# A change to a kernel

A Trainium2 kernel in raw Bass. Each change is traced through the code before it is run; then its result is given, and at the end why.

## The inputs

From the reference program:

~~~python
D_MODEL = 2048
BATCH = 1
SEQ = 256
DEPTH = 1
MLA_HEADS = 8
MLA_Q_RANK = 512
MLA_KV_RANK = 256
MLA_NOPE_DIM = 128
MLA_ROPE_DIM = 64
MLA_V_DIM = 128
MLA_QK_DIM = MLA_NOPE_DIM + MLA_ROPE_DIM
MLA_Q_BLOCK = 128
MOBA_HEADS = 8
MOBA_HEAD_DIM = 128
MOBA_BLOCK = 256
MOBA_TOPK = 3
MOBA_Q_CHUNK = 32
MLA_WIDTH = MLA_HEADS * MLA_V_DIM
MOBA_WIDTH = MOBA_HEADS * MOBA_HEAD_DIM
MIX_WIDTH = MLA_WIDTH + MOBA_WIDTH
IN_SPLITS = (MLA_Q_RANK, MLA_KV_RANK, MLA_ROPE_DIM, MOBA_WIDTH, MOBA_WIDTH, MOBA_WIDTH)
IN_PROJ_DIM = sum(IN_SPLITS)
FFN_DIM = 5632
ROPE_THETA = 10000.0
NORM_EPS = 1e-6
NEG_INF = -1e30
kernel_name = "hymba_mla_moba_macaron_block"
_drawn_inputs = setup_inputs
def setup_inputs(seed: int = 0) -> dict:
    key = jax.random.key(seed)
    ks = jax.random.split(key, 24)
    def w(k, fan_in, fan_out):
        return jax.random.normal(k, (DEPTH, fan_in, fan_out), jnp.float32) * fan_in ** -0.5
    def g(k, n):
        return 1.0 + 0.02 * jax.random.normal(k, (DEPTH, n), jnp.float32)
    return {
        "x": jax.random.normal(ks[0], (BATCH, SEQ, D_MODEL), jnp.float32),
        "ffn1_pre_g": g(ks[1], D_MODEL),
        "ffn1_w_gate": w(ks[2], D_MODEL, FFN_DIM),
        "ffn1_w_up": w(ks[3], D_MODEL, FFN_DIM),
        "ffn1_w_down": w(ks[4], FFN_DIM, D_MODEL),
        "ffn1_post_g": g(ks[5], D_MODEL),
        "mix_pre_g": g(ks[6], D_MODEL),
        "w_in": w(ks[7], D_MODEL, IN_PROJ_DIM),
        "mla_q_norm_g": g(ks[8], MLA_Q_RANK),
        "mla_kv_norm_g": g(ks[9], MLA_KV_RANK),
        "mla_w_uq": w(ks[10], MLA_Q_RANK, MLA_HEADS * MLA_QK_DIM),
        "mla_w_ukv": w(ks[11], MLA_KV_RANK, MLA_HEADS * (MLA_NOPE_DIM + MLA_V_DIM)),
        "mla_out_g": g(ks[12], MLA_WIDTH),
        "moba_out_g": g(ks[13], MOBA_WIDTH),
        "w_out": w(ks[14], MIX_WIDTH, D_MODEL),
        "mix_post_g": g(ks[15], D_MODEL),
        "ffn2_pre_g": g(ks[16], D_MODEL),
        "ffn2_w_gate": w(ks[17], D_MODEL, FFN_DIM),
        "ffn2_w_up": w(ks[18], D_MODEL, FFN_DIM),
        "ffn2_w_down": w(ks[19], FFN_DIM, D_MODEL),
        "ffn2_post_g": g(ks[20], D_MODEL),
    }
def setup_inputs(seed=0):
    import zlib
    import numpy as np
    out = dict(_drawn_inputs(seed))
    spreads = {}
    factors = {'ffn1_pre_g': 3.056,
     'ffn1_post_g': 4.423,
     'mla_q_norm_g': 6.387,
     'mla_kv_norm_g': 4.056,
     'mla_out_g': 22.667,
     'moba_out_g': 21.73,
     'mix_post_g': 10.629,
     'ffn2_pre_g': 19.875,
     'ffn2_post_g': 35.069}
    for name, (base, spread) in spreads.items():
        noise = np.random.default_rng([zlib.crc32(name.encode()), seed]).standard_normal(out[name].shape)
        drawn = base * np.exp(spread * noise) if base else spread * noise
        out[name] = __import__('jax').numpy.asarray(drawn.astype(out[name].dtype))
    for name, factor in factors.items():
        out[name] = (out[name] * factor).astype(out[name].dtype)
    return out
~~~

## The kernel

This version passes the check below. Parts that the changes do not touch are left out, as marked.

~~~python
from collections import namedtuple
from contextlib import ExitStack
import numpy as np
import concourse.bass as bass
from concourse import mybir
P = 128
TILES = 2
TOKENS = P * TILES
D = 2048
DC = D // P
FFN = 5632
FB = 256
N_FB = FFN // FB
FC = FFN // P
HEADS = 8
HD = 128
ROPE = 64
Q_RANK, KV_RANK = 512, 256
QC, KVC = Q_RANK // P, KV_RANK // P
BANK = 512
RAW = 4
PIECE = 2048
# ... lines 23 to 30 left out
GU1 = 0
# ... lines 32 to 38 left out
PIECES = DOWN2 + FC
# ... lines 40 to 57 left out
MOBA_TAB, MLA_TAB = 3 * HD // 2, 3 * ROPE // 2
# ... lines 59 to 64 left out
Piece = namedtuple("Piece", "index slot fills split")
def piece(first, i=0, step=0):
    return Piece(first + step * i, first % RAW, first // RAW + (step // RAW) * i, first % 2)
def build_layer(nc, x, xT_in, stream, gains, post_gains, rope, out):
    ctx = ExitStack()
    with ctx:
        def sb(name, shape, dt=F32, stack=ctx):
            return stack.enter_context(nc.sbuf_tensor(name, shape, dt))
        def sem(name):
            return ctx.enter_context(nc.semaphore(name))
        rows = sb("rows", [P, TILES, D])
        raw = sb("raw", [P, RAW, PIECE])
        w_hi = sb("w_hi", [P, 2, PIECE], F32R)
        w_lo = sb("w_lo", [P, 2, PIECE], F32R)
        gain_row = sb("gain_row", [P, D])
        ident = sb("ident", [P, P])
        mask = sb("mask", [P, 2 * P])
        gain = sb("gain", [P, G_ROWS])
        tab = sb("tab", [P, TILES, MOBA_TAB + MLA_TAB])
# ... lines 84 to 89 left out
        shift = sb("shift", [P, 2, TILES])
        total = sb("total", [P, 2, TILES])
        rtotal = sb("rtotal", [P, 2, TILES])
        with ExitStack() as s:
            act_hi = sb("act_hi", [P, DC, TOKENS], F32R, s)
# ... lines 95 to 101 stand in the diff
        with ExitStack() as s:
            mix_hi = sb("mix_hi", [P, DC // 2, TOKENS], F32R, s)
            mix_lo = sb("mix_lo", [P, DC // 2, TOKENS], F32R, s)
# ... lines 105 to 114 stand in the diff
            hid = sb("hid", [P, TILES, FB], F32, s)
        with ExitStack() as s:
            sb("junk_at", [P, 2, 2, 2, TOKENS], F32, s)
            junk = sb("junk", [P, D], BF16, s)
        lat_hi = sb("lat_hi", [P, QC + KVC, TOKENS], F32R)
        lat_lo = sb("lat_lo", [P, QC + KVC, TOKENS], F32R)
        with ExitStack() as s:
            xT = sb("xT", [P, DC, TOKENS], F32, s)
        with ExitStack() as s:
            scaled = sb("scaled", [P, TILES, D], F32, s)
        with ExitStack() as s:
            lat = sb("lat", [P, TILES, Q_RANK + KV_RANK + ROPE], F32, s)
        masked = sb("masked", [P, 2, 3 * P])
        probsT = sb("probsT", [P, 2, 3 * P])
        sb("lat_pad", [P, 128])
# ... lines 130 to 136 stand in the diff
        rows_landed = [sem(f"rows_landed{t}") for t in range(TILES)]
        gains_landed = sem("gains_landed")
        tab_landed = sem("tab_landed")
        gain_row_landed = sem("gain_row_landed")
        raw_landed = [sem(f"raw_landed{s}") for s in range(RAW)]
# ... lines 142 to 145 left out
        hi_ready = sem("hi_ready")
        lo_ready = sem("lo_ready")
# ... lines 148 to 158 left out
        taken = sem("taken")
        turned = sem("turned")
        kept = sem("kept")
        tab_scaled = sem("tab_scaled")
        rot_step = sem("rot_step")
# ... lines 164 to 173 stand in the diff
        shifted = sem("shifted")
        probs_ready = sem("probs_ready")
        probs_turned = sem("probs_turned")
        probs_kept = sem("probs_kept")
        head_ready = sem("head_ready")
# ... lines 179 to 184 left out
        def result(block, t):
            return banks[:, 2 * (block % 2) + t, :]
        def tile_of(t):
            return slice(t * P, (t + 1) * P)
        def quarter(k):
            return slice(k * BANK, (k + 1) * BANK)
        def down_banks(half, t):
            return ((6, 0), (2, 4))[half][t]
        def turn_at(turn, k, j):
            bank = ((0, 6, 4, 6) if turn == 2 else (6, 4, 6, 4))[k] + j // 2
            return banks[:, bank, (j % 2) * TOKENS:(j % 2 + 1) * TOKENS]
        def act_split(turn, c):
            if turn == 2 and c < DC // 2:
                return mix_hi[:, c, :], mix_lo[:, c, :]
            return act_hi[:, c, :], act_lo[:, c, :]
        def turned_chunk(turn, c):
            return xT[:, c, :] if turn == 0 else turn_at(turn, c // 4, c % 4)
# ... lines 202 to 205 left out
        def _(sp):
            def raw_free(pc):
                if not (isinstance(pc.index, int) and pc.index < RAW):
                    sp.wait_ge(lo_ready, pc.index - RAW + 1)
            def load(pc, width=PIECE):
                raw_free(pc)
                sp.dma_start(raw[:, pc.slot, 0:width], stream[bass.ds(pc.index, 1), :, 0:width]
                             .rearrange("o p n -> (o p) n")).then_inc(raw_landed[pc.slot], 16)
            def load_from(first, end):
                with sp.Fori(0, (end - first) // RAW) as i:
                    for n in range(RAW):
                        load(piece(first + n, i, RAW))
# ... lines 218 to 230 stand in the diff
                if n - RAW < TILES:
                    sp.dma_start(rows[:, n - RAW, :], x_dram[:, n - RAW, :]).then_inc(rows_landed[n - RAW], 16)
            sp.dma_start(gain_row[:, :], post_gains[0, :].partition_broadcast(P)).then_inc(gain_row_landed, 16)
            sp.dma_start(tab[:, :, :], rope.rearrange("(t p) n -> p t n", p=P)).then_inc(tab_landed, 16)
            load_from(2 * RAW, IN + 4)
# ... lines 236 to 247 left out
            for t in range(TILES):
                for k in range(4):
                    sp.wait_ge(rows_ready, 24 + 4 * t + k + 1)
                    sp.dma_start(out_dram[:, t, quarter(k)], rows[:, t, quarter(k)]).then_inc(stored, 16)
            sp.wait_ge(stored, 16 * 4 * TILES)
        @block.gpsimd
        def _(pool):
            nc.gpsimd.memset(mask[:, :], 0.0).then_inc(mask_cleared, 1)
            nc.gpsimd.memset(ident[:, :], 0.0)
            nc.gpsimd.memset(minus_half[:, :], -0.5).then_inc(zeroed, 1)
            pool.wait_ge(zeroed, 1)
            nc.gpsimd.affine_select(out=ident[:, :], in_=ident[:, :], compare_op=ALU.not_equal, fill=1.0,
# ... lines 260 to 264 left out
            def step(ins):
                ins.then_inc(var_ready, 1)
# ... lines 267 to 289 left out
            inverse_rms(R_MOBA, 1, HEADS * HD, 1.0, col=0)
            inverse_rms(R_MLA, 1, HEADS * HD, 1.0, col=1)
# ... lines 292 to 295 left out
        def _(act):
            def take_high(pc, width=PIECE):
                act.wait_ge(raw_landed[pc.slot], 16 * (pc.fills + 1))
                if not (isinstance(pc.index, int) and pc.index < 2):
                    act.wait_ge(piece_used, pc.index - 1)
                nc.scalar.activation(w_hi[:, pc.split, 0:width], raw[:, pc.slot, 0:width], ACT.Copy)\
                  .then_inc(hi_ready, 1)
            def turn_high(turn, k, chunks=range(4)):
                if turn:
                    act.wait_ge(quad_turned, 4 * (turn - 1) + k + 1)
                elif k:
                    act.wait_ge(xT_landed[k - 1], 16)
                for j in chunks:
                    c = 4 * k + j
                    nc.scalar.activation(act_split(turn, c)[0], turned_chunk(turn, c), ACT.Copy,
                                         scale=gain[:, DC * turn + c:DC * turn + c + 1]).then_inc(act_hi_ready, 1)
# ... lines 312 to 318 left out
            def gate(stage, b, parity):
                first, job = (B_GU1, R_PRE1) if stage == GU1 else (B_GU2, R_PRE2)
                if not (isinstance(b, int) and b == 0):
# ... lines 322 to 324 left out
                                         scale=rs[:, job, t:t + 1]).then_inc(silu_ready, 1)
            def keep_hidden(stage, b):
                first = T_GU1 if stage == GU1 else T_GU2
                act.wait_ge(turned, first + b + 1)
                nc.scalar.copy(hidT[:, bass.ds(2 * b, 2), :],
# ... lines 330 to 350 stand in the diff
                    take_high(piece(stage + 3))
                turn_high(turn, 3)
                if turn == 0:
                    for t in range(TILES):
                        take_high(piece(stage + 3 + t))
                        act.wait_ge(rows_landed[t], 16)
                        square(rows[:, t, :], junk[:, :], t, 0)
                    take_high(piece(stage + 5))
                else:
                    for t in range(TILES):
                        square(rows[:, t, :], junk[:, :], t, 0)
                    take_high(piece(stage + 4))
                    take_high(piece(stage + 5))
                act.wait_ge(rs_ready, rs_of(R_PRE1 if stage == GU1 else R_PRE2))
                gate(stage, 0, 0)
                take_high(piece(stage + 6))
                take_high(piece(stage + 7))
                keep_hidden(stage, 0)
                with act.Fori(0, (N_FB - 2) // 2) as n:
                    for e in range(2):
                        for i in range(4):
                            take_high(piece(stage + 8 + 4 * e + i, n, 8))
# ... lines 373 to 375 left out
            def take_high_down(pc, n):
                act.wait_ge(raw_landed[pc.slot], 16 * (pc.fills + 1))
                act.wait_ge(piece_used, pc.index - 1)
                nc.scalar.activation(w_hi[:, pc.split, :], raw[:, pc.slot, :], ACT.Copy).then_inc(hi_ready, 1)
                nc.scalar.copy(hid_split[:, pc.split, 0], hidT[:, bass.ds(2 * n, 2), :]).then_inc(hid_hi_ready, 1)
            def square_down(stage, half):
                done = (half + 1) * HALF
                for t in range(TILES):
# ... lines 384 to 387 left out
                    b = down_banks(half, t)
                    square(banks[:, b:b + 2, :].rearrange("p b n -> p (b n)"), junk[:, 0:D // 2], t, half)
# ... lines 390 to 403 left out
            def keep_qk(j):
                act.wait_ge(turned, T_QK + 1 + j)
                for t in range(TILES):
                    ins = nc.scalar.copy(qkT[:, bass.ds(4 * j, 4), tile_of(t)],
                                         banks[:, 4 + t, :].rearrange("p (h n) -> p h n", h=4))
                ins.then_inc(kept, 1)
            def latent_high(first, chunks, bank, g):
                for c in range(chunks):
                    nc.scalar.activation(lat_hi[:, first + c, :],
                                         banks[:, bank + c // 2, (c % 2) * TOKENS:(c % 2 + 1) * TOKENS],
                                         ACT.Copy, scale=gain[:, g + c:g + c + 1]).then_inc(lat_hi_ready, 1)
            def square_latent(tiles_taken, cols, col):
                act.wait_ge(taken, tiles_taken)
                for t in range(TILES):
                    square(lat[:, t, cols], junk_mix[:, 0:cols.stop - cols.start], t, col)
            def keep_q2(j):
                act.wait_ge(turned, T_UQ + j + 1)
# ... lines 421 to 427 stand in the diff
                for t in range(TILES):
                    b = banks[:, 4 + t, :].rearrange("p (h n) -> p h n", h=4)
                    ins = nc.scalar.copy(k2T[:, 2 * j:2 * j + 2, tile_of(t)], b[:, 0:2, :])
                ins.then_inc(kept, 1)
            def mix_in():
                turn_high(1, 0)
                turn_high(1, 1)
                take_high(piece(IN + 2))
                turn_high(1, 2)
                take_high(piece(IN + 3))
                turn_high(1, 3)
                for t in range(TILES):
                    square(rows[:, t, :], junk[:, :], t, 0)
                take_high(piece(IN + 4), 4 * LAT)
                take_high(piece(IN + 5), 4 * LAT)
                take_high(piece(IN + 6), 4 * LAT)
                take_high(piece(IN + 7), 4 * LAT)
                act.wait_ge(turned, T_CQ + 1)
                latent_high(0, QC, 4, G_Q)
                take_high(piece(IN + 8))
                take_high(piece(IN + 9))
                square_latent(2 * B_IN + 2, slice(0, Q_RANK), 3)
                square_latent(2 * B_IN + 4, slice(Q_RANK, Q_RANK + KV_RANK), 2)
                take_high(piece(IN + 10))
# ... lines 452 to 458 stand in the diff
                            take_high(piece(IN + 12 + 4 * e + i, n, 8))
                        keep_qk(2 * n + e)
                for i in range(4):
                    take_high(piece(IN + 28 + i))
            def take_high_half(pc, half):
                cols = slice(half * PIECE // 2, (half + 1) * PIECE // 2)
                if half == 0:
                    act.wait_ge(raw_landed[pc.slot], 16 * (pc.fills + 1))
                    act.wait_ge(piece_used, pc.index - 1)
                ins = nc.scalar.activation(w_hi[:, pc.split, cols], raw[:, pc.slot, cols], ACT.Copy)
                if half == 1:
                    ins.then_inc(hi_ready, 1)
            def latent_up():
                uq_width = QC * 2 * (HD + ROPE)
                for j in range(UQ_BLOCKS):
                    take_high(piece(UQ + j), uq_width)
                keep_q2(0)
                take_high(piece(UKV), KVC * BANK)
                keep_q2(1)
                take_high(piece(UKV + 1), KVC * BANK)
                keep_q2(2)
                take_high(piece(UKV + 2), KVC * BANK)
                keep_q2(3)
                take_high(piece(UKV + 3), KVC * BANK)
# ... lines 483 to 500 left out
            def keep_probs(u):
# ... lines 502 to 505 left out
                nc.scalar.copy(probsT[:, a, :], banks[:, 2 + a, 0:3 * P]).then_inc(probs_kept, 1)
            def square_heads(half, t):
                act.wait_ge(head_out, (half + 1) * HEADS)
# ... lines 509 to 562 left out
        def _(dve):
            def take_low(pc, width=PIECE):
                dve.wait_ge(hi_ready, pc.index + 1)
                nc.vector.tensor_tensor(w_lo[:, pc.split, 0:width], raw[:, pc.slot, 0:width],
                                        w_hi[:, pc.split, 0:width], ALU.subtract).then_inc(lo_ready, 1)
            def turn_low(turn, k, chunks=range(4)):
                for j in chunks:
                    c = 4 * k + j
                    if turn == 0 and k == 0:
                        dve.wait_ge(act_hi_ready, j + 1)
                    elif j % 2 == 0:
                        dve.wait_ge(act_hi_ready, DC * turn + c + 2)
                    nc.vector.scalar_tensor_tensor(
                        out=act_split(turn, c)[1], in0=turned_chunk(turn, c),
                        scalar=gain[:, DC * turn + c:DC * turn + c + 1], in1=act_split(turn, c)[0], op0=ALU.mult, op1=ALU.subtract).then_inc(act_ready, 1)
# ... lines 578 to 586 left out
            def add_residual(job, turn, scale_last, following=None):
                def add(k, t):
# ... lines 589 to 592 left out
                    nc.vector.scalar_tensor_tensor(
                        out=rows[:, t, quarter(k)], in0=scaled[:, t, quarter(k)], scalar=rs[:, job, t:t + 1],
                        in1=rows[:, t, quarter(k)], op0=ALU.mult, op1=ALU.add).then_inc(rows_ready, 1)
# ... lines 596 to 612 left out
            def gate_up(stage):
                take_low(piece(stage + 4))
                take_low(piece(stage + 5))
                dve.wait_ge(rs_ready, rs_of(R_PRE1 if stage == GU1 else R_PRE2))
# ... lines 617 to 625 left out
            def take_low_down(pc, n, hid_base):
                dve.wait_ge(hi_ready, pc.index + 1)
                nc.vector.tensor_tensor(w_lo[:, pc.split, :], raw[:, pc.slot, :], w_hi[:, pc.split, :],
                                        ALU.subtract)
                dve.wait_ge(hid_hi_ready, pc.index - hid_base + 1)
                nc.vector.tensor_tensor(hid_split[:, pc.split, 1], hidT[:, bass.ds(2 * n, 2), :],
                                        hid_split[:, pc.split, 0], ALU.subtract).then_inc(lo_ready, 1)
            def scale_down(half, sums_before, t):
                cols = slice(half * D // 2, (half + 1) * D // 2)
                dve.wait_ge(squared, sums_before + t + 1)
                b = down_banks(half, t)
                nc.vector.tensor_tensor(scaled[:, t, cols], banks[:, b:b + 2, :].rearrange("p b n -> p (b n)"),
                                        gain_row[:, cols], ALU.mult).then_inc(y_scaled, 1)
# ... lines 639 to 670 left out
            def rotate_done(a, b, to, count):
                dve.wait_ge(rot_step, count)
                return nc.vector.tensor_tensor(to, a, b, ALU.add)
            def rotate_qk(j, parity):
                dve.wait_ge(piece_used, j * 4 + (IN + 4 * 3))
                dve.wait_ge(turned, T_QK + j)
                for t in range(TILES):
# ... lines 678 to 680 left out
                    to = turn_in[:, t, :].rearrange("p (h a d) -> p h a d", h=4, a=2)
                    a, b, to = rotate(to, of, tab_r[:, t, :], 4, HD // 2)
                    rotate_done(a, b, to, j * 2 + (2 + t + 1)).then_inc(taken, 1)
            def scale_latent(b, width, at):
                dve.wait_ge(piece_used, IN + 4 * (b + 1))
                for t in range(TILES):
                    nc.vector.tensor_scalar(lat[:, t, at:at + width], result(b, t)[:, 0:width],
                                            rs[:, R_PRE_MIX, t:t + 1], None, ALU.mult).then_inc(taken, 1)
            def latent_low(first, chunks, bank, g):
                for c in range(chunks):
                    if c % 2 == 0:
                        dve.wait_ge(lat_hi_ready, first + c + 2)
                    nc.vector.scalar_tensor_tensor(
                        out=lat_lo[:, first + c, :],
                        in0=banks[:, bank + c // 2, (c % 2) * TOKENS:(c % 2 + 1) * TOKENS],
                        scalar=gain[:, g + c:g + c + 1], in1=lat_hi[:, first + c, :],
                        op0=ALU.mult, op1=ALU.subtract).then_inc(lat_ready, 1)
            def scale_v1(n, parity):
                dve.wait_ge(piece_used, IN + 4 * (7 + n))
                for t in range(TILES):
                    nc.vector.tensor_scalar(v1[:, t, quarter(n)], result(parity, t),
                                            rs[:, R_PRE_MIX, t:t + 1], None, ALU.mult).then_inc(taken, 1)
            def mix_in():
# ... lines 704 to 713 left out
                dve.wait_ge(tab_landed, 16)
                dve.wait_ge(taken, 2 * B_IN + 4)
                for t in range(TILES):
                    at = Q_RANK + KV_RANK
                    if t == 1:
# ... lines 719 to 726 stand in the diff
                    nc.vector.tensor_scalar(tab_r[:, t, :], tab[:, t, 0:MOBA_TAB], rs[:, R_PRE_MIX, t:t + 1],
                                            None, ALU.mult).then_inc(tab_scaled, 1)
                latent_low(QC, KVC, 6, G_KV)
                dve.wait_ge(tab_scaled, 2)
                with dve.Fori(0, 2) as n:
# ... lines 732 to 741 left out
            def split_q2(j):
                dve.wait_ge(piece_used, UQ + j + 1)
                dve.wait_ge(turned, T_UQ + j)
                for t in range(TILES):
                    if t == 1:
                        dve.wait_ge(taken, 2 * (B_UQ + j) + 1)
                    of = result(j, t)[:, 0:2 * (HD + ROPE)].rearrange("p (h n) -> p h n", h=2)
                    nc.vector.tensor_scalar(turn_in[:, t, 0:2 * HD].rearrange("p (h n) -> p h n", h=2),
                                            of[:, :, 0:HD], rs[:, R_Q, t:t + 1], None, ALU.mult)
                    to = turn_in[:, t, 2 * HD:2 * HD + 2 * ROPE].rearrange("p (h a d) -> p h a d", h=2, a=2)
                    a, b, to = rotate(to, of[:, :, HD:].rearrange("p h (a d) -> p h a d", a=2),
                                      tab_q[:, t, :], 2, ROPE // 2)
                    rotate_done(a, b, to, 10 + 2 * j + t + 1).then_inc(taken, 1)
            def split_kv2(j):
                dve.wait_ge(turned, T_UKV + j)
                dve.wait_ge(piece_used, UKV + j + 1)
                for t in range(TILES):
                    of = result(j, t).rearrange("p (h n) -> p h n", h=2)
                    nc.vector.tensor_scalar(turn_in[:, t, 0:2 * HD].rearrange("p (h n) -> p h n", h=2),
                                            of[:, :, 0:HD], rs[:, R_KV, t:t + 1], None, ALU.mult)
                    nc.vector.tensor_scalar(v2[:, t, 2 * j * HD:(2 * j + 2) * HD].rearrange("p (h n) -> p h n", h=2),
                                            of[:, :, HD:], rs[:, R_KV, t:t + 1], None, ALU.mult).then_inc(taken, 1)
            def latent_up():
                uq_width = QC * 2 * (HD + ROPE)
                dve.wait_ge(rs_ready, rs_of(R_KV))
                for t in range(TILES):
                    nc.vector.tensor_scalar(tab_q[:, t, :], tab[:, t, MOBA_TAB:], rs[:, R_Q, t:t + 1],
# ... lines 769 to 789 left out
            def mask_scores(u):
# ... lines 791 to 799 left out
                nc.vector.tensor_tensor_reduce(
                    out=masked[:, a, P:], in0=s[:, P:3 * P], in1=mask[:, :], scale=1.0, scalar=3 * MASKED,
                    op0=ALU.add, op1=ALU.max, accum_out=peak[:, a, 1:2]).then_inc(peaked, 1)
# ... lines 803 to 810 left out
            def divide_head(u):
                a = u % 2
                at = u * HD
                dve.wait_ge(totalled, u + 1)
                dve.wait_ge(head_ready, u + 1)
                for t in range(TILES):
                    ins = nc.vector.tensor_scalar(heads[:, t, at:at + HD], banks[:, 4 + a, tile_of(t)],
                                                  rtotal[:, a, t:t + 1], None, ALU.mult)
                ins.then_inc(head_out, 1)
            def take_low_half(pc, half):
                cols = slice(half * PIECE // 2, (half + 1) * PIECE // 2)
                dve.wait_ge(hi_ready, pc.index + 1)
                ins = nc.vector.tensor_tensor(w_lo[:, pc.split, cols], raw[:, pc.slot, cols],
                                              w_hi[:, pc.split, cols], ALU.subtract)
                if half == 1:
                    ins.then_inc(lo_ready, 1)
            def scale_heads(k):
                for t in range(TILES):
                    nc.vector.tensor_scalar(heads[:, t, quarter(k)], heads[:, t, quarter(k)],
                                            rs[:, R_MOBA if k < 2 else R_MLA, t:t + 1], None, ALU.mult)\
                      .then_inc(rows_ready, 1)
            def attention():
                for u in range(2, 2 * HEADS + 3):
# ... lines 834 to 849 left out
                    if u in (HEADS + 7, HEADS + 8):
                        turn_low(2, 0, ((0, 1), (2, 3))[u - HEADS - 7])
                turn_low(2, 1)
            def mix_out():
# ... lines 854 to 858 left out
                turn_low(2, 2)
                take_low(piece(OUT + 3))
                turn_low(2, 3)
# ... lines 862 to 866 left out
                        scale_out(n - 1, t)
                    take_low(piece(OUT + 4 * n + 2))
                    take_low(piece(OUT + 4 * n + 3))
                take_low(piece(GU2))
            def scale_out(n, t):
# ... lines 872 to 887 stand in the diff
            take_low(piece(GU1 + 3))
            gate_up(GU1)
            down(GU1, DOWN1, 2, 1)
            take_low(piece(IN))
            add_residual(R_POST1, 1, lambda t: scale_down(1, 4, t), IN)
# ... lines 893 to 901 left out
        def _(pe):
# ... lines 903 to 906 left out
            def turn(n_turn, k):
# ... lines 908 to 914 left out
                for t in range(TILES):
                    pe.wait_ge(rows_ready, 8 * (n_turn - 1) + 2 * k + t + 1)
                    for j in range(4):
                        c = 4 * k + j
                        mm = nc.tensor.transpose(turn_at(n_turn, k, j)[:, tile_of(t)],
# ... lines 920 to 937 stand in the diff
                        mm = three_passes(result(parity, t)[:, 0:width], act_hi[:, c, tile_of(t)],
                                          act_lo[:, c, tile_of(t)], rhs_hi[:, j, :], rhs_lo[:, j, :],
                                          start=(c == 0), stop=(c == DC - 1))
                mm.then_inc(piece_used, 1)
            def first_block(at, blk, n_turn):
                if n_turn:
                    turn(n_turn, 0)
                    turn(n_turn, 1)
                dense_piece(piece(at), 0, blk, 0, BANK, n_turn)
                if n_turn:
                    turn(n_turn, 2)
                dense_piece(piece(at + 1), 1, blk, 0, BANK, n_turn)
                if n_turn:
                    turn(n_turn, 3)
                dense_piece(piece(at + 2), 2, blk, 0, BANK, n_turn)
                dense_piece(piece(at + 3), 3, blk, 0, BANK, n_turn)
            def turn_hidden(stage, b):
                blocks, keeps = ((B_GU1, K_GU1) if stage == GU1 else (B_GU2, K_GU2))
                if not (isinstance(b, int) and b == 0):
                    pe.wait_ge(kept, keeps + b)
                pe.wait_ge(taken, b * 2 + (2 * blocks + 2))
                for c in range(2):
                    for t in range(TILES):
                        mm = nc.tensor.transpose(banks[:, 4, c * TOKENS + t * P:c * TOKENS + (t + 1) * P],
                                                 hid[:, t, tile_of(c)], ident[:, :])
                mm.then_inc(turned, 1)
            def gate_up(stage, n_turn):
                blocks = B_GU1 if stage == GU1 else B_GU2
# ... lines 966 to 976 left out
            def down_piece(pc, half, first=False):
                pe.wait_ge(lo_ready, pc.index + 1)
                rhs_hi, rhs_lo = cut(w_hi, pc.split, 2, D // 2), cut(w_lo, pc.split, 2, D // 2)
                for t in range(TILES):
                    b = down_banks(half, t)
                    for j in range(2):
                        hi = hid_split[:, pc.split, 0, j, tile_of(t)]
                        lo = hid_split[:, pc.split, 1, j, tile_of(t)]
                        for lhs, rhs in ((hi, rhs_hi), (hi, rhs_lo), (lo, rhs_hi)):
                            for n in range(2):
                                mm = nc.tensor.matmul(banks[:, b + n, :], lhs, rhs[:, j, quarter(n)],
                                                      start=first and j == 0 and lhs is hi and rhs is rhs_hi, stop=True, skip_group_check=True)
                    mm.then_inc(piece_used if t else tile0_done, 1)
            def down(gu_stage, stage):
                blocks, keeps = ((B_GU1, K_GU1) if gu_stage == GU1 else (B_GU2, K_GU2))
# ... lines 992 to 998 left out
                pe.wait_ge(kept, keeps + N_FB)
# ... lines 1000 to 1004 left out
            def turn_latent(first, chunks, bank, col, count):
                pe.wait_ge(taken, count)
                for c in range(chunks):
                    for t in range(TILES):
                        mm = nc.tensor.transpose(banks[:, bank + c // 2, (c % 2) * TOKENS + t * P:
                                                       (c % 2) * TOKENS + (t + 1) * P],
                                                 lat[:, t, col + c * P:col + (c + 1) * P], ident[:, :])
                return mm
            def turn_qk(j):
                pe.wait_ge(taken, j * 2 + (2 * (B_IN + 2) + 2))
                pe.wait_ge(kept, K_QK + j)
                for t in range(TILES):
                    for h in range(4):
                        mm = nc.tensor.transpose(banks[:, 4 + t, tile_of(h)], turn_in[:, t, tile_of(h)], ident[:, :])
                mm.then_inc(turned, 1)
            def mix_in():
                first_block(IN, B_IN, 1)
                for i in range(4):
                    dense_piece(piece(IN + 4 + i), i, B_IN + 1, 1, LAT)
                    if i == 1:
                        pe.wait_ge(act_ready, 2 * DC)
                        turn_latent(0, QC, 4, 0, 2 * B_IN + 2).then_inc(turned, 1)
                for i in range(4):
                    dense_piece(piece(IN + 8 + i), i, B_IN + 2, 0)
# ... lines 1029 to 1036 stand in the diff
                    for e in range(2):
                        for i in range(4):
                            dense_piece(piece(IN + 12 + 4 * e + i, n, 8), i, n * 2 + (B_IN + 3 + e), 1 - e)
                            if i == 1:
                                turn_qk(2 * n + e)
                for i in range(4):
                    dense_piece(piece(IN + 28 + i), i, B_IN + 7, 1)
            def latent_block(pc, blk, first, chunks, rhs, width):
                pe.wait_ge(lo_ready, pc.index + 1)
                pe.wait_ge(taken, 2 * blk - 2)
                rhs_hi, rhs_lo = rhs
                for c in range(chunks):
                    for t in range(TILES):
                        mm = three_passes(result(blk, t)[:, 0:width], lat_hi[:, first + c, tile_of(t)],
                                          lat_lo[:, first + c, tile_of(t)], rhs_hi[:, c, :], rhs_lo[:, c, :],
                                          start=(c == 0), stop=(c == chunks - 1))
                return mm
            def turn_q2(j):
# ... lines 1055 to 1065 stand in the diff
                pe.wait_ge(kept, K_UKV + j)
                for t in range(TILES):
                    for h in range(2):
                        mm = nc.tensor.transpose(banks[:, 4 + t, tile_of(h)], turn_in[:, t, tile_of(h)], ident[:, :])
                mm.then_inc(turned, 1)
            def latent_up():
                width = 2 * (HD + ROPE)
                for j in range(UQ_BLOCKS):
                    pc = piece(UQ + j)
                    rhs = [cut(w, pc.split, QC, width) for w in (w_hi, w_lo)]
# ... lines 1076 to 1078 left out
                for j in range(UKV_BLOCKS):
                    pc = piece(UKV + j)
                    rhs = [cut(w, pc.split, KVC, BANK) for w in (w_hi, w_lo)]
# ... lines 1082 to 1091 left out
            def scores(u):
                s = banks[:, 6 + u % 2, :]
                if u >= 2:
                    pe.wait_ge(peaked, u - 1)
                h = u % HEADS
                for t, at in ((0, slice(0, P)), (1, slice(P, 3 * P))):
                    keys = slice(0, (t + 1) * P)
                    if u < HEADS:
                        mm = nc.tensor.matmul(s[:, at], qkT[:, h, tile_of(t)], qkT[:, HEADS + h, keys],
# ... lines 1101 to 1107 stand in the diff
                pe.wait_ge(probs_ready, u + 1)
                if u >= 2:
                    pe.wait_ge(probs_kept, u - 1)
                for n in range(3):
                    mm = nc.tensor.transpose(banks[:, 2 + a, tile_of(n)], probs[:, a, tile_of(n)], ident[:, :])
                mm.then_inc(probs_turned, 1)
            def weigh_values(u):
                a, h = u % 2, u % HEADS
                values = v1 if u < HEADS else v2
                cols = slice(h * HD, (h + 1) * HD)
# ... lines 1118 to 1120 left out
                nc.tensor.matmul(banks[:, 4 + a, 0:P], probsT[:, a, 0:P], values[:, 0, cols], start=True, stop=True)
                nc.tensor.matmul(banks[:, 4 + a, P:2 * P], probsT[:, a, P:2 * P], values[:, 0, cols],
                                 start=True, stop=False)
                nc.tensor.matmul(banks[:, 4 + a, P:2 * P], probsT[:, a, 2 * P:], values[:, 1, cols],
                                 start=False, stop=True).then_inc(head_ready, 1)
            def attention():
                for u in range(3, 2 * HEADS + 3):
                    if u == HEADS:
                        pe.wait_ge(kept, K_GU2)
# ... lines 1130 to 1134 left out
                    if u == HEADS + 5:
                        turn(2, 0)
                    if u == HEADS + 8:
                        turn(2, 1)
            def out_piece(pc, i, n, n_turn=None):
                pe.wait_ge(lo_ready, pc.index + 1)
                rhs_hi, rhs_lo = cut(w_hi, pc.split, 4, BANK), cut(w_lo, pc.split, 4, BANK)
                def chunk(j, t):
                    c = 4 * i + j
                    hi, lo = act_split(2, c)
                    return three_passes(result(n, t), hi[:, tile_of(t)], lo[:, tile_of(t)],
                                        rhs_hi[:, j, :], rhs_lo[:, j, :], start=(c == 0), stop=(c == DC - 1))
                if i < 3:
                    for j in range(4):
                        if n_turn is not None:
                            pe.wait_ge(act_ready, DC * n_turn + 4 * i + j + 1)
                        for t in range(TILES):
                            mm = chunk(j, t)
                    mm.then_inc(piece_used, 1)
                else:
                    if n_turn is not None:
                        pe.wait_ge(act_ready, DC * (n_turn + 1))
                    for t in range(TILES):
                        for j in range(4):
                            mm = chunk(j, t)
                        mm.then_inc(piece_used if t else tile0_done, 1)
# ... lines 1161 to 1193 left out
def lay_out_weights(w):
    stream = np.zeros((PIECES, P, PIECE), np.float32)
    def put(first, a):
        groups, cols, chunks, _, width = a.shape
        a = a.transpose(1, 0, 3, 2, 4).reshape(cols * groups, P, chunks * width)
        stream[first:first + cols * groups, :, 0:chunks * width] = a
    def cut_up(m, chunks, width):
        rows, cols = m.shape
# ... lines 1202 to 1216 left out
def kernel(**inputs):
# ... lines 1218 to 1235 left out
    ins = {f"in_{n}": a for n, a in arrays.items()}
    return run_bass_kernel_spmd(nc, [ins], core_ids=[0]).results[0]["out_rows"]
~~~

## The check

Each version is built for the chip and then run in the instruction-level simulator with its race detector on. The run must end, and the outputs must be finite and agree with the reference within bounds. A version can fail by a data race, a semaphore race, a deadlock, NaN or inf, wrong values, a read of memory that it has not written, or a refusal by the build. The simulator fills memory that was never written with NaN and refuses most reads of bytes that still belong to an earlier tile. The race detector takes semaphore waits and drains, with what follows from them, as order. Queue order serves between TensorE's matmuls and transposes, except in the row-tile case below; on another engine it does not order a compute instruction's write after an earlier compute instruction's read, whatever the distance. It also counts as data races, when nothing orders them, two engines on one PSUM bank and 32-partition quadrant, reads included; two matmuls from different row tiles of one tiling mode into one bank and quadrant; and two Pool instructions in which different Q7 cores both read or both write the same 16 partitions, the cores being counted from each operand's start partition. A wait on an engine's compute instruction covers its earlier compute instructions. Most reads of SBUF or PSUM bytes last written under another tensor's name are refused, padding included.

## Change 1, to the kernel above

~~~diff
--- before.py
+++ after.py
@@ -95,7 +95,8 @@
             act_lo = sb("act_lo", [P, DC, TOKENS], F32R, s)
         q2T = sb("q2T", [P, HEADS, TOKENS])
         k2T = sb("k2T", [P, HEADS, TOKENS])
-        q2pT = sb("q2pT", [ROPE, HEADS, TOKENS])
+        q2pT = sb("q2pT", [P, HEADS // 2, TOKENS])
+        sb("q2p_pad", [P, HEADS // 2, TOKENS])
         v2 = sb("v2", [P, TILES, HEADS * HD])
         with ExitStack() as s:
             hidT = sb("hidT", [P, FC, TOKENS], F32, s)
@@ -105,10 +106,9 @@
         qkT = sb("qkT", [P, 2 * HEADS, TOKENS])
         v1 = sb("v1", [P, TILES, HEADS * HD])
         heads = sb("heads", [P, TILES, D])
-        k2pT = sb("k2pT", [ROPE, TOKENS])
-        tab_r = sb("tab_r", [P, TILES, MOBA_TAB])
+        k2pT = sb("k2pT", [P, 2, TOKENS])
         tab_q = sb("tab_q", [P, TILES, MLA_TAB])
-        sb("hid_pad", [P, 192])
+        sb("hid_pad", [P, 320])
         with ExitStack() as s:
             hid_split = sb("hid_split", [P, 2, 2, 2, TOKENS], F32R, s)
             silu = sb("silu", [P, TILES, FB], F32, s)
@@ -130,7 +130,7 @@
         turn_in = sb("turn_in", [P, TILES, BANK])
         rot_a = sb("rot_a", [P, BANK])
         rot_b = sb("rot_b", [P, BANK])
-        sb("scaled_pad", [P, 384])
+        tab_r = sb("tab_r", [P, TILES, MOBA_TAB])
         junk_mix = probs[:, 0, 0:256].bitcast(BF16)
         banks = ctx.enter_context(nc.psum_tensor("banks", [P, 8, BANK], F32))
         xT_landed = [sem(f"xT_landed{k}") for k in range(1, 4)]
@@ -164,10 +164,10 @@
         pe_rows = sem("pe_rows")
         lat_hi_ready = sem("lat_hi_ready")
         lat_ready = sem("lat_ready")
-        chunk_landed = [sem(f"chunk_landed{j}") for j in range(2)]
-        xT_first_landed = [sem(f"xT_first_landed{j}") for j in range(2)]
-        first_hi_ready = sem("first_hi_ready")
-        first_lo_ready = sem("first_lo_ready")
+        chunk_landed = [sem(f"chunk_landed{j}") for j in range(4)]
+        xT_pair_landed = [sem(f"xT_pair_landed{j}") for j in range(2)]
+        chunk_hi_ready = sem("chunk_hi_ready")
+        chunk_lo_ready = sem("chunk_lo_ready")
         y_scaled = sem("y_scaled")
         scores_ready = sem("scores_ready")
         peaked = sem("peaked")
@@ -218,13 +218,23 @@
             def load_gain_row(n, uses):
                 sp.wait_ge(y_scaled, uses)
                 sp.dma_start(gain_row[:, :], post_gains[n, :].partition_broadcast(P)).then_inc(gain_row_landed, 16)
+            def load_chunk(j):
+                sp.dma_start(raw[:, 0, quarter(j)], stream[0, :, quarter(j)]).then_inc(chunk_landed[j], 16)
             for j in range(2):
-                sp.dma_start(raw[:, 0, quarter(j)], stream[0, :, quarter(j)]).then_inc(chunk_landed[j], 16)
-                sp.dma_start(xT[:, 2 * j:2 * j + 2, :], xT_in[:, 2 * j:2 * j + 2, :])\
-                  .then_inc(xT_first_landed[j], 16)
-            sp.dma_start(raw[:, 0, PIECE // 2:], stream[0, :, PIECE // 2:]).then_inc(raw_landed[0], 16)
+                load_chunk(j)
+                sp.dma_start(xT[:, 2 * j:2 * j + 2, :], xT_in[:, 2 * j:2 * j + 2, :]).then_inc(xT_pair_landed[j], 16)
+            sp.wait_ge(chunk_landed[0], 16)
+            load_chunk(2)
+            sp.wait_ge(xT_pair_landed[0], 16)
+            load_chunk(3)
             for n in range(1, RAW):
+                if n == 1:
+                    sp.wait_ge(chunk_landed[1], 16)
+                else:
+                    sp.wait_ge(raw_landed[n - 1], 16)
                 load(piece(n))
+                if n == 1:
+                    sp.wait_ge(chunk_landed[3], 16)
                 sp.dma_start(xT[:, 4 * n:4 * n + 4, :], xT_in[:, 4 * n:4 * n + 4, :]).then_inc(xT_landed[n - 1], 16)
             for n in range(RAW, 2 * RAW):
                 load(piece(n))
@@ -330,21 +340,25 @@
                                banks[:, 4, :].rearrange("p (c n) -> p c n", c=2)).then_inc(kept, 1)
             def gate_up(stage, turn):
                 if turn == 0:
-                    for j in range(2):
+                    for j in range(4):
                         act.wait_ge(chunk_landed[j], 16)
                         nc.scalar.activation(w_hi[:, 0, quarter(j)], raw[:, 0, quarter(j)], ACT.Copy)\
-                          .then_inc(first_hi_ready, 1)
-                        act.wait_ge(xT_first_landed[j], 16)
+                          .then_inc(chunk_hi_ready if j < 3 else hi_ready, 1)
                         if j == 0:
                             act.wait_ge(gains_landed, 16)
-                        turn_high(turn, 0, range(2 * j, 2 * j + 2))
-                    act.wait_ge(raw_landed[0], 16)
-                    nc.scalar.activation(w_hi[:, 0, PIECE // 2:], raw[:, 0, PIECE // 2:], ACT.Copy)\
-                      .then_inc(hi_ready, 1)
-                    take_high(piece(stage + 1))
+                        if j % 2 == 0:
+                            act.wait_ge(xT_pair_landed[j // 2], 16)
+                        turn_high(turn, 0, (j,))
+                    act.wait_ge(raw_landed[1], 16)
+                    for half in range(2):
+                        cols = slice(half * PIECE // 2, (half + 1) * PIECE // 2)
+                        nc.scalar.activation(w_hi[:, 1, cols], raw[:, 1, cols], ACT.Copy)\
+                          .then_inc(hi_ready if half else chunk_hi_ready, 1)
+                        if half == 0:
+                            turn_high(turn, 1, (0, 1))
                 else:
                     turn_high(turn, 0)
-                turn_high(turn, 1)
+                turn_high(turn, 1, range(4) if turn else (2, 3))
                 take_high(piece(stage + 2))
                 turn_high(turn, 2)
                 if turn:
@@ -421,7 +435,7 @@
                 for t in range(TILES):
                     b = banks[:, 4 + t, :].rearrange("p (h n) -> p h n", h=4)
                     nc.scalar.copy(q2T[:, 2 * j:2 * j + 2, tile_of(t)], b[:, 0:2, :])
-                    ins = nc.scalar.copy(q2pT[:, 2 * j:2 * j + 2, tile_of(t)], b[0:ROPE, 2:4, :])
+                    ins = nc.scalar.copy(q2pT[:, j, tile_of(t)], b[:, 2, :])
                 ins.then_inc(kept, 1)
             def keep_k2(j):
                 act.wait_ge(turned, T_UKV + j + 1)
@@ -452,7 +466,7 @@
                 take_high(piece(IN + 11))
                 act.wait_ge(turned, T_CKV + 1)
                 latent_high(QC, KVC, 6, G_KV)
-                nc.scalar.copy(k2pT[:, :], banks[0:ROPE, 7, 0:TOKENS]).then_inc(kept, 1)
+                nc.scalar.copy(k2pT[:, :, :], banks[:, 7, :].rearrange("p (v n) -> p v n", v=2)).then_inc(kept, 1)
                 with act.Fori(0, 2) as n:
                     for e in range(2):
                         for i in range(4):
@@ -719,8 +733,11 @@
                         dve.wait_ge(pe_rows, 1)
                     of = lat[:, t, at:at + ROPE].rearrange("p (h a d) -> p h a d", h=1, a=2)
                     to = turn_in[:, t, 0:ROPE].rearrange("p (h a d) -> p h a d", h=1, a=2)
+                    again = turn_in[:, t, 2 * ROPE:3 * ROPE].rearrange("p (h a d) -> p h a d", h=1, a=2)
+                    nc.vector.memset(turn_in[:, t, ROPE:2 * ROPE], 0.0)
                     a, b, to = rotate(to, of, tab[:, t, MOBA_TAB:], 1, ROPE // 2)
-                    rotate_done(a, b, to, t + 1).then_inc(pe_rows, 1)
+                    rotate_done(a, b, to, t + 1)
+                    nc.vector.tensor_tensor(again, a, b, ALU.add).then_inc(pe_rows, 1)
                 take_low(piece(IN + 10))
                 take_low(piece(IN + 11))
                 for t in range(TILES):
@@ -872,16 +889,23 @@
                 dve.wait_ge(squared, 16 + 2 * n + t + 1)
                 nc.vector.tensor_tensor(scaled[:, t, quarter(n)], result(n, t), gain_row[:, quarter(n)],
                                         ALU.mult).then_inc(y_scaled, 1)
-            for j in range(2):
-                dve.wait_ge(first_hi_ready, j + 1)
+            for j in range(4):
+                if j < 3:
+                    dve.wait_ge(chunk_hi_ready, j + 1)
+                else:
+                    dve.wait_ge(hi_ready, 1)
                 nc.vector.tensor_tensor(w_lo[:, 0, quarter(j)], raw[:, 0, quarter(j)], w_hi[:, 0, quarter(j)],
-                                        ALU.subtract).then_inc(first_lo_ready, 1)
-                turn_low(0, 0, range(2 * j, 2 * j + 2))
-            dve.wait_ge(hi_ready, 1)
-            nc.vector.tensor_tensor(w_lo[:, 0, PIECE // 2:], raw[:, 0, PIECE // 2:], w_hi[:, 0, PIECE // 2:],
-                                    ALU.subtract).then_inc(lo_ready, 1)
-            take_low(piece(GU1 + 1))
-            turn_low(0, 1)
+                                        ALU.subtract).then_inc(chunk_lo_ready if j < 3 else lo_ready, 1)
+                turn_low(0, 0, (j,))
+            for half in range(2):
+                cols = slice(half * PIECE // 2, (half + 1) * PIECE // 2)
+                if half == 0:
+                    dve.wait_ge(chunk_hi_ready, 4)
+                else:
+                    dve.wait_ge(hi_ready, 2)
+                nc.vector.tensor_tensor(w_lo[:, 1, cols], raw[:, 1, cols], w_hi[:, 1, cols],
+                                        ALU.subtract).then_inc(lo_ready if half else chunk_lo_ready, 1)
+                turn_low(0, 1, (2 * half, 2 * half + 1))
             take_low(piece(GU1 + 2))
             turn_low(0, 2)
             turn_low(0, 3)
@@ -920,18 +944,22 @@
                                                  source[:, t, c * P:(c + 1) * P], ident[:, :])
                 mm.then_inc(quad_turned, 1)
             def dense_piece(pc, i, blk, parity, width=BANK, n_turn=None):
-                halves = isinstance(pc.index, int) and pc.index == 0
-                if not halves:
+                early = pc.index if isinstance(pc.index, int) and pc.index < 2 else None
+                if early is None:
                     pe.wait_ge(lo_ready, pc.index + 1)
                 if i == 0 and not (isinstance(blk, int) and blk in (B_GU1, B_GU1 + 1)):
                     pe.wait_ge(taken, blk * 2 - 2)
                 rhs_hi, rhs_lo = cut(w_hi, pc.split, 4, width), cut(w_lo, pc.split, 4, width)
                 for j in range(4):
                     c = 4 * i + j
-                    if halves and j < 2:
-                        pe.wait_ge(first_lo_ready, j + 1)
-                    elif halves and j == 2:
+                    if early == 0 and j < 3:
+                        pe.wait_ge(chunk_lo_ready, j + 1)
+                    elif early == 0:
                         pe.wait_ge(lo_ready, 1)
+                    elif early == 1 and j == 0:
+                        pe.wait_ge(chunk_lo_ready, 4)
+                    elif early == 1 and j == 2:
+                        pe.wait_ge(lo_ready, 2)
                     if n_turn is not None:
                         pe.wait_ge(act_ready, DC * n_turn + c + 1)
                     for t in range(TILES):
@@ -1029,8 +1057,11 @@
                     if i == 1:
                         turn_latent(QC, KVC, 6, Q_RANK, 2 * B_IN + 4)
                         pe.wait_ge(pe_rows, 2)
-                        for t in range(TILES):
-                            mm = nc.tensor.transpose(banks[0:ROPE, 7, tile_of(t)], turn_in[:, t, 0:ROPE], ident[:, :])
+                        for v in range(2):
+                            for t in range(TILES):
+                                at = v * TOKENS + t * P
+                                mm = nc.tensor.transpose(banks[:, 7, at:at + P],
+                                                         turn_in[:, t, v * ROPE:v * ROPE + P], ident[:, :])
                         mm.then_inc(turned, 1)
                 pe.wait_ge(lat_ready, QC)
                 with pe.Fori(0, 2) as n:
@@ -1055,11 +1086,8 @@
                 pe.wait_ge(taken, 2 * (B_UQ + j) + 2)
                 pe.wait_ge(kept, K_UQ + j)
                 for t in range(TILES):
-                    for h in range(2):
-                        nc.tensor.transpose(banks[:, 4 + t, tile_of(h)], turn_in[:, t, tile_of(h)], ident[:, :])
-                        at = 2 * HD + h * ROPE
-                        mm = nc.tensor.transpose(banks[0:ROPE, 4 + t, tile_of(2 + h)],
-                                                 turn_in[:, t, at:at + ROPE], ident[:, :])
+                    for h in range(3):
+                        mm = nc.tensor.transpose(banks[:, 4 + t, tile_of(h)], turn_in[:, t, tile_of(h)], ident[:, :])
                 mm.then_inc(turned, 1)
             def turn_k2(j):
                 pe.wait_ge(taken, 2 * (B_UKV + j) + 2)
@@ -1101,7 +1129,8 @@
                                               start=True, stop=True)
                     else:
                         nc.tensor.matmul(s[:, at], q2T[:, h, tile_of(t)], k2T[:, h, keys], start=True, stop=False)
-                        mm = nc.tensor.matmul(s[:, at], q2pT[:, h, tile_of(t)], k2pT[:, keys], start=False, stop=True)
+                        mm = nc.tensor.matmul(s[:, at], q2pT[:, h // 2, tile_of(t)], k2pT[:, h % 2, keys],
+                                              start=False, stop=True)
                 mm.then_inc(scores_ready, 1)
             def turn_probs(u):
                 a = u % 2
~~~

### Trace

1. The hunks, in order:
   - q2pT goes from [64,8,256] to [128,4,256], plus a pad.
   - k2pT becomes [128,2,256]; tab_r leaves this region and hid_pad grows to 320.
   - tab_r takes the place of scaled_pad.
   - Semaphores: chunk_landed now has four, xT_pair_landed has two, and chunk_hi_ready and chunk_lo_ready replace the "first" pair.
   - Sync queue: piece 0 is loaded as four chunks, with pacing waits between loads.
   - ACT gate_up: piece 0 in quarters, piece 1 in halves.
   - keep_q2 uses one stacked copy; the k2pT copy takes all of bank 7.
   - DVE rope: a memset and a second sum into turn_in.
   - DVE start: quarters and halves.
   - PE dense_piece waits on the new semaphores.
   - PE rope transposes into bank 7, 512 columns; turn_q2 does three transposes per tile.
   - Scores read q2pT[:, h // 2] and k2pT[:, h % 2].

2. Space.
   - act_hi and act_lo take 16384 bytes each. Over them q2T 8192, k2T 8192, q2pT 4096, pad 4096 and v2 8192 make 32768, so v2 stays where it was.
   - Over hidT (44*256*4 = 45056): qkT 16384, v1 8192, heads 16384, k2pT 2048, tab_q 768 and pad 1280 make 45056.
   - Over scaled (16384): 6656 for masked, probsT and lat_pad, turn_in 4096, rot_a 2048, rot_b 2048 and tab_r 1536 make 16384.
   All three totals match the old ones.

3. Does the moved tab_r overwrite a live scaled tail? It covers tile 1, columns 1664 to 2047. Its write follows `dve.wait_ge(taken, 2 * B_IN + 4)`, and DVE itself makes those increments in scale_latent, after add_residual. A wait on an engine's compute instruction covers its earlier compute instructions, so the scaled reads are finished. The printed reads of tab_r in rotate_qk come before scale_out writes scaled again. This one closes.

4. Is the rope algebra right? For q2, turn_in columns 256 to 383 hold head 2j in the first 64 and head 2j+1 in the next 64. The third transpose puts them on partitions 0-63 and 64-127 of q2pT[:, j]. For k2, columns 0-63 are the rope, 64-127 zero, 128-191 the rope again. v=0 takes 0:128 (rope, zeros) and v=1 takes 64:192 (zeros, rope). Head 5 reads q2pT[:, 2] with k2pT[:, 1], so it uses the lower partitions only. The zero half multiplies finite values.

5. Are turn_in and the rot buffers safe around the new DVE lines? The memset at t=0 comes after the `taken` wait of step 3. `again` reads a and b after `rotate_done` has waited on rot_step. `pe_rows` is now incremented by the second sum, which covers the first and the memset. The t=1 rotation waits for pe_rows 1 before it rewrites rot_a, and PE waits for 2. The body of rotate is left out; the shapes given to `to` and `again` are the same.

6. Bank 7: the rope now fills 512 columns. Its earlier user is turn 1 (banks 6 and 7). PE has waited `act_ready, 2 * DC` before turn_latent, so both readers are done. turn_latent with two chunks stays in bank 6. ACT copies bank 7 after `turned` reaches T_CKV+1. The order holds.

7. Counts at the start, on ACT and DVE. chunk_hi_ready: 1, 2, 3 from quarters 0 to 2, 4 from piece 1's first half. hi_ready: 1 from quarter 3, 2 from piece 1's second half. DVE waits for 1, 2, 3, then hi_ready 1, then chunk_hi_ready 4, then hi_ready 2. On act_hi_ready, DVE asks for 1 to 4 in turn, then 6 and 8. ACT supplies chunks 4 and 5 between the halves and 6 and 7 after them. PE asks chunk_lo_ready 1, 2, 3, lo_ready 1, chunk_lo_ready 4, lo_ready 2. All are reachable, with one incrementing engine each.

8. Pacing on the sync queue: it waits for chunk_landed[0], xT_pair_landed[0], chunk_landed[1], chunk_landed[3], raw_landed[1] and raw_landed[2], each for 16. Every one follows its own DMA in that queue. The queue therefore reaches piece 4 without a cycle, needing lo_ready 1 there.

9. What did the removed line carry? It was `sp.dma_start(raw[:, 0, PIECE // 2:], ...).then_inc(raw_landed[0], 16)`. That was piece 0's increment of raw_landed[0]. The new load_chunk ends in `.then_inc(chunk_landed[j], 16)` for all four j, and the loop `for n in range(1, RAW)` loads pieces 1 to 3 into slots 1 to 3. Does anything still depend on the missing 16?

10. piece(4) gives slot 4 % 4 = 0 and fills 4 // 4 = 1. The helper piece() is unchanged. take_high waits `raw_landed[pc.slot], 16 * (pc.fills + 1)`, that is raw_landed[0] >= 32. ACT reaches it in gate_up with turn 0: `take_high(piece(stage + 3 + t))` at t=1, stage GU1 = 0. Sync's load of piece 4 brings raw_landed[0] from 0 to 16. Before, piece 0 had given 16 and this gave 32.

11. Can another increment supply the rest? The next load into slot 0 is piece 8, first in load_from(2 * RAW, ...). It runs raw_free: `sp.wait_ge(lo_ready, pc.index - RAW + 1)`, lo_ready >= 5. The fifth lo_ready comes from DVE's take_low(piece(4)), which waits hi_ready >= 5. The fifth hi_ready comes from ACT's take_high(piece(4)), the instruction waiting for 32. This is a closed cycle: ACT on raw_landed[0], DVE on hi_ready, sync on lo_ready. The later left-out sync lines sit behind that queue and cannot help.

12. Does a race come first? Piece 4 overwrites raw slot 0 after lo_ready 1. That increment is DVE's fourth quarter, behind its earlier three, each of which waited for ACT's quarter. The slot is free. The new DVE subtracts have all inputs starting at partition 0, so the different-quadrant hazard in the Trainium skill's page "VectorE: DVE Perf Modes" does not arise.

13. Weighing: the layouts, bank 7 and the split starts hold. The unmet count on raw_landed[0] is certain on every schedule and comes in the first FFN stage, before any rope code. The forecast is that the run stops with ACT at piece 4 waiting for 32 while the semaphore stands at 16.

Verdict before the run: it deadlocks (chance of passing: 3 in 100).

### Result

The version deadlocked.

~~~text
DeadlockException: Deadlock detected!
simulate(): machine quiescent with 45 timeline(s) still parked — deadlock:
  core 0 I-1658: parked on SemWait { wait: SyncWait { sync_type: semaphore, id: 116, ant_name: Some("hi_ready"), wait_mode: sem_ge_imm, wait_value: Some(5), wait_reg: None }, receive_overhead_ns: 7 }
  core 0 I-3000: parked on SemWait { wait: SyncWait { sync_type: semaphore, id: 117, ant_name: Some("lo_ready"), wait_mode: sem_ge_imm, wait_value: Some(5), wait_reg: None }, receive_overhead_ns: 29 }
~~~

## Trying a fix

Steps 9 to 11 found it. `hi_ready` 5 is DVE's piece 4; `lo_ready` 5 fits PE's piece 4. The other 43 timelines, ACT's `raw_landed[0]` wait among them, are cut. Chunk 3 must supply piece 0's missing 16.

~~~diff
--- before.py
+++ after.py
@@ -165,5 +165,5 @@
         lat_hi_ready = sem("lat_hi_ready")
         lat_ready = sem("lat_ready")
-        chunk_landed = [sem(f"chunk_landed{j}") for j in range(4)]
+        chunk_landed = [sem(f"chunk_landed{j}") for j in range(3)] + raw_landed[:1]
         xT_pair_landed = [sem(f"xT_pair_landed{j}") for j in range(2)]
         chunk_hi_ready = sem("chunk_hi_ready")
~~~

Chunk 3 now brings `raw_landed[0]` to 16, piece 4 to 32, and later fills regain their counts. Both waits on `chunk_landed[3]` become waits for 16 on that semaphore. Sync passes its own before issuing piece 4, whose load also follows `lo_ready` 1 and thus ACT's wait, so no semaphore race should arise. The remaining risk is a fault in the rope layouts or the moved `tab_r`, which the deadlock kept from running; their counts and totals agree. Chance of passing: 88 in 100.

The patched version passed the check.

The pass confirms that the missing 16 on `raw_landed[0]` was the fault; the patched version was not run on a chip. The patch cures it: quarter 3 gives piece 0's credit again, and no split, pacing wait or layout is given up. The first try's reading of `lo_ready` 5 as PE's piece 4 rests partly on left-out lines of `gate_up`. No hunk was tested alone.

## Why change 1 failed

The deciding rule is the code's own count: each fill of a raw slot adds 16 to that slot's `raw_landed`, and `take_high` waits for 16 * (pc.fills + 1). Before the change, the load of `raw[:, 0, PIECE // 2:]` gave the first credit, although the two quarters before it had semaphores of their own. A chip would be harmed too: these are real semaphore waits in a cycle, and the run would hang (not run).

The trace in hindsight. The forecast was right, and steps 9 to 11 decided it. One sentence of step 4 is false: head 5 does not use the lower partitions, because `k2pT[:, 1]` holds zeros on partitions 0-63 and the rope on 64-127, where the same step puts odd head 2j+1, so head 5 uses partitions 64-127. The algebra still holds, and the forecast did not rest on it. Step 5 leaned on the left-out body of `rotate`, and said so. The deadlock comes before any rope code, so it leaves steps 4 to 6 unsettled by itself. The patched version kept those layouts and passed, which settles the layouts for the simulator.

To carry over. When a load is split and its pieces get new completion semaphores, recount the old semaphore at every later wait on it, such as `16 * (pc.fills + 1)`; a dropped credit leaves each of these waits short, and the wait never ends where the next increment itself depends on the use that is waiting.
